# A change to a kernel

A Trainium2 kernel in raw Bass. Each change is traced through the code before it is run; then its result is given, and at the end why.

## The inputs

From the reference program:

~~~python
D_MODEL = 1024
BATCH = 1
SEQ = 256
DEPTH = 1
CHUNK = 64
N_META = 16
BLOCK = math.gcd(N_META, CHUNK)
N_MIXERS = 2
N_LAYERS_A = (DEPTH + N_MIXERS - 1) // N_MIXERS
N_LAYERS_B = DEPTH // N_MIXERS
EPS = 1e-6
D_FF = 2816
A_HEADS = 8
A_DK = D_MODEL // 2 // A_HEADS
A_DV = D_MODEL // A_HEADS
A_CONV = 4
A_QK = A_HEADS * A_DK
A_V = A_HEADS * A_DV
A_COLS = 2 * A_QK + 2 * A_V + 2 * A_HEADS
B_HEADS = 8
B_DK = 128
B_DV = D_MODEL // B_HEADS
B_F = B_HEADS * B_DK
B_I = B_HEADS * B_DV
B_COLS = 2 * B_F + 2 * B_I
DEPTH_2 = 2
HEAD_DIM = 64
N_ATT_HEADS = 8
ATT_WIDTH = N_ATT_HEADS * HEAD_DIM
N_CONV_GROUPS = 8
CONV_WIDTH = 512
MIX_WIDTH = ATT_WIDTH + CONV_WIDTH
IN_COLS = 4 * ATT_WIDTH + 4 * CONV_WIDTH
CONV_K = 3
DILATED_CONFIGS = ((128, 1), (512, 4), (2048, 16))
NUM_BUCKETS = 32
MAX_DISTANCE = 1024
Q_BLOCK = 128
_drawn_inputs = setup_inputs
def setup_inputs(seed=0):
    out = dict(first_inputs(seed))
    for name, value in second_inputs(seed + 1).items():
        if name != "x":
            out[name + "_2"] = value
    return out
def setup_inputs(seed=0):
    import zlib
    import numpy as np
    out = dict(_drawn_inputs(seed))
    spreads = {}
    factors = {'a_conv_b': 3.932, 'rel_bias_2': 3.425, 'post_norm_g_2': 4.11}
    for name, (base, spread) in spreads.items():
        noise = np.random.default_rng([zlib.crc32(name.encode()), seed]).standard_normal(out[name].shape)
        drawn = base * np.exp(spread * noise) if base else spread * noise
        out[name] = __import__('jax').numpy.asarray(drawn.astype(out[name].dtype))
    for name, factor in factors.items():
        out[name] = (out[name] * factor).astype(out[name].dtype)
    return out
~~~

## The kernel

This version passes the check below. Parts that the changes do not touch are left out, as marked.

~~~python
from contextlib import ExitStack
from functools import partial
import numpy as np
import concourse.bass as bass
from concourse import mybir
F32 = mybir.dt.float32
F32R = mybir.dt.float32r
ALU = mybir.AluOpType
ACT = mybir.ActivationFunctionType
AX_X = mybir.AxisListType.X
P = 128
D = 1024
KT = D // P
S = 256
NMETA = 16
T = S + NMETA
DFF = 2816
NF = DFF // P
NH = 8
EPS = 1e-6
# ... lines 21 to 27 left out
V_NG = 0
# ... lines 29 to 37 left out
C_ID = 0
C_ONE = C_ID + 128
C_MASK = C_ONE + 128
# ... lines 41 to 49 left out
def shape_constants():
# ... lines 51 to 62 left out
    mult = (np.abs(rel) <= 64).astype(np.float64) + (rel % 4 == 0) + (rel % 16 == 0)
    lm = np.where(mult > 0, np.log(np.maximum(mult, 1.0)), NEG)
    tab[0:8, 512:1023] = lm[None, :].astype(np.float32)
    return c, tab
class Eng:
    def __init__(self, sem):
        self.sem, self.n, self.ops, self.seen = sem, 0, [], {}
    def wait(self, *marks):
        for m in marks:
            if m is not None and self.seen.get(id(m[0]), 0) < m[1]:
                self.seen[id(m[0])] = m[1]
                self.ops.append((None, m))
    def __call__(self, fn, *after):
        self.wait(*after)
        self.n += 1
        self.ops.append((fn, (self.sem, 1)))
        return (self.sem, self.n)
    def quiet(self, fn, *after):
        self.wait(*after)
        self.ops.append((fn, None))
    def dma(self, fn, mark, *after):
        self.wait(*after)
        self.ops.append((fn, (mark[0], 16)))
        return mark
    def replay(self, eng):
        for fn, m in self.ops:
            if fn is None:
                eng.wait_ge(m[0], m[1])
            elif m is None:
# ... lines 92 to 94 left out
def build(nc, xT, wst, wada, vec, cst, tab, rb, outT):
    ctx = ExitStack()
    with ctx:
        def sb(name, shape, dt=F32, c=ctx):
            return c.enter_context(nc.sbuf_tensor(name, shape, dt))
        def sem(name):
            return ctx.enter_context(nc.semaphore(name))
        NRAW, NW, NADR = 5, 5, 3
        raw = sb("raw", [P, NRAW, CH])
        w1 = sb("w1", [P, NW, CH], F32R)
        w2 = sb("w2", [P, NW, CH], F32R)
        hT = sb("hT", [P, KT, T])
        u1 = sb("u1", [P, KT, T], F32R)
# ... lines 108 to 114 stand in the diff
        gh = sb("gh", [P, 24])
        cact = sb("cact", [P, KT])
        mod = sb("mod", [P, 48])
        G2 = sb("G2", [P, 2, KT])
        GP2 = sb("GP2", [P, 2, KT])
        sst = sb("sst", [P, 4])
        rst = sb("rst", [P, 4])
        eps3 = sb("eps3", [P, 4])
        Bt = sb("Bt", [P, NH, 384])
        ps = ctx.enter_context(nc.psum_tensor("ps", [P, 8, 512], F32))
        se = {k: sem("s_" + k) for k in ("pe", "act", "dve", "pool")}
        pe, act, dve, pool = (Eng(se[k]) for k in ("pe", "act", "dve", "pool"))
        sp = Eng(None)
        s_raw = [sem(f"s_raw{i}") for i in range(NRAW)]
        s_ada = [sem(f"s_ada{i}") for i in range(NADR)]
        s_in = [sem(f"s_in{i}") for i in range(6)]
        s_x = [sem(f"s_x{i}") for i in range(4)]
        s_out, s_msk = sem("s_out"), sem("s_msk")
        ident = cs[:, C_ID:C_ID + 128]
        ones = cs[:, C_ONE:C_ONE + 128]
        drt = nc.dram_tensor("bias_rows", [NH, 512], F32)
        m_vec = sp.dma(partial(nc.sync.dma_start, vc[:, :], vec), (s_in[2], 16))
        m_x = []
        for q in range(4):
            m_x += 2 * [sp.dma(partial(nc.sync.dma_start, hT[:, 2 * q:2 * q + 2, :], xT[:, 2 * q:2 * q + 2, :]),
                               (s_x[q], 16))]
        m_cst = sp.dma(partial(nc.sync.dma_start, cs[:, 0:C_MASK], cst[:, 0:C_MASK]), (s_in[0], 16))
# ... lines 142 to 144 left out
        def load():
# ... lines 146 to 148 left out
            landed[c] = sp.dma(partial(nc.sync.dma_start, raw[:, c % NRAW, :], wst[c]), m, freed.get(c - NRAW))
        def advance(upto):
            while st["split"] <= min(upto, NCHUNK - 1):
# ... lines 152 to 156 left out
                m = act(partial(nc.scalar.copy, a, r), landed[c], used.get(c - NW))
                split[c] = freed[c] = dve(partial(nc.vector.tensor_tensor, b, r, a.bitcast(F32), ALU.subtract),
                                          m, landed[c], used.get(c - NW))
# ... lines 160 to 168 left out
        free = {b: None for b in range(8)}
# ... lines 170 to 174 left out
        def tile_products(out, c, kt, x1, x2, first, last, mark):
            o = (kt % 8) * P
            a, b = w1[:, c % NW, o:o + P], w2[:, c % NW, o:o + P]
            pe.quiet(partial(nc.tensor.matmul, out, a, x1, start=first, stop=False))
            pe.quiet(partial(nc.tensor.matmul, out, a, x2, start=False, stop=False))
            f = partial(nc.tensor.matmul, out, b, x1, start=False, stop=last)
# ... lines 181 to 183 left out
        def head(x1, x2, n, high, low, order=range(KT), hook=None, nb=HB):
# ... lines 185 to 187 left out
            if high is um1:
                warm(5)
            for i, kt in enumerate(order):
# ... lines 191 to 194 left out
                for b, c in zip(b_, c_):
                    for w in (w1, w2):
                        pe.quiet(partial(nc.tensor.matmul, ps[:, b, 0:n], w[:, c % NW, o:o + P], x1[:, kt, :],
                                         start=i == 0 and w is w1, stop=False))
                pe.wait(low[kt])
                for b, c in zip(b_, c_):
                    f = partial(nc.tensor.matmul, ps[:, b, 0:n], w1[:, c % NW, o:o + P], x2[:, kt, :], start=False,
                                stop=i == KT - 1)
                    if i < KT - 1:
                        pe.quiet(f)
                    else:
                        m = pe(f)
                        done_chunk(c, m)
                        ready.append((b, m))
        def block(x1, x2, n, mid=None):
            if ready:
                return ready.pop(0)
            b = take()
            c = chunk()
            pe.wait(free[b])
            for kt in range(KT):
                if mid and kt == KT - 2:
                    mid()
                m = tile_products(ps[:, b, 0:n], c, kt, x1[:, kt, :], x2[:, kt, :], kt == 0, kt == KT - 1,
# ... lines 219 to 238 stand in the diff
                    end = t % 8 == 7 or kt == n_k - 1
                    m = tile_products(ps[:, b, 0:n], c, t, x1[:, kt, :], x2[:, kt, :], kt == 0, kt == n_k - 1, end)
                    if t % 8 == 7:
                        done_chunk(c, m)
                    t += 1
                evac(j, b, m)
# ... lines 245 to 247 left out
        def ada_load():
# ... lines 249 to 251 left out
            ada_land[k] = sp.dma(partial(nc.sync.dma_start, adr[:, k % NADR, :], wada[k]),
                                 (s_ada[k % NADR], 16 * (k // NADR + 1)), ada_used.get(k - NADR))
        def ada_step(acc, guard=None):
# ... lines 255 to 257 left out
            a, w, c = acc[:, 1024 * third:1024 * third + 1024], sb_adr[k // 24][:, k % NADR, :], cact[:, kt:kt + 1]
            if kt == 0:
                m = dve(partial(nc.vector.tensor_scalar, a, w, c, None, ALU.mult), ada_land[k], m_cact, guard)
            else:
                m = dve(partial(nc.vector.scalar_tensor_tensor, a, w, c, a, ALU.mult, ALU.add), ada_land[k],
                        acc_m[third])
            ada_used[k] = acc_m[third] = m
# ... lines 265 to 273 stand in the diff
            for _ in range(count):
                pe.quiet(partial(nc.tensor.matmul, ps[:, 4, 0:128], ones, ones, start=True, stop=True))
        def fill(count):
            for _ in range(min(count, len(ad_q))):
                l, n, b, f = ad_q.pop(0)
                if n == 0:
                    pe.wait(free[b], *acc_m.values())
                if n < 23:
                    pe.quiet(f)
                else:
                    ad["done"] = (l, b, pe(f))
# ... lines 285 to 334 stand in the diff
            if ad_q:
# ... lines 336 to 356 stand in the diff
                    a = act(partial(nc.scalar.copy, u1[:, k, 0:n], tmp[:, i, 0:n]), m, ustate["use"])
                    out.append((k, i, a, None))
                else:
                    a = act(partial(nc.scalar.activation, u1[:, k, 0:n], tmp[:, i, 0:n], ACT.Identity,
                                                                  bias=shift(k)), m, ustate["use"])
                    out.append((k, i, a, shift(k)))
# ... lines 363 to 371 stand in the diff
                m = dve(partial(nc.vector.tensor_tensor, u2[:, k, 0:n], tmp[:, i, 0:n],
                                                        u1[:, k, 0:n].bitcast(F32), ALU.subtract), a)
            else:
                m = dve(partial(nc.vector.scalar_tensor_tensor, u2[:, k, 0:n], tmp[:, i, 0:n], s,
                                                               u1[:, k, 0:n].bitcast(F32), ALU.add,
                                                               ALU.subtract), a)
            tmpr[i] = m
            um[k] = m
        def sums_of(n, off, h_marks, np_=5):
            q, sl = {}, {}
            for k in range(KT):
                if k:
                    i = sl[k] = state["sqi"] % 4
                    state["sqi"] += 1
# ... lines 386 to 404 stand in the diff
        m_eps = pool(partial(nc.gpsimd.memset, eps3[:, :], -0.5))
        m_sst = pool(partial(nc.gpsimd.memset, sst[:, :], 1.0))
        dve.wait(m_sst)
        m_th = act(partial(nc.scalar.activation, tmp[:, 0, 0:8], vc[:, V_C:V_C + 8], ACT.Tanh, scale=0.5), m_vec)
        m_t = dve(partial(nc.vector.scalar_tensor_tensor, tmp[:, 1, 0:8], tmp[:, 0, 0:8], 1.0, vc[:, V_C:V_C + 8],
                                                         ALU.add, ALU.mult), m_th, m_vec)
        m_cact = dve(partial(nc.vector.tensor_scalar, cact[:, :], tmp[:, 1, 0:8], 0.5, None, ALU.mult), m_t)
        for i, g in enumerate((1, 5)):
            m_gh = dve(partial(nc.vector.tensor_scalar, gh[:, 8 * i:8 * i + 8],
# ... lines 414 to 419 stand in the diff
        tb, brow = ygf[0:32, 0:1024], ygf[0:8, 1088:1600]
        m_sel = sp.dma(partial(nc.sync.dma_start, cs[0:8, C_SEL:NCONST], cst[0:8, C_SEL:NCONST]), (s_in[1], 16))
        m_msk = sp.dma(partial(nc.sync.dma_start, cs[:, C_MASK:C_EH + 64], cst[:, C_MASK:C_EH + 64]),
                       (s_msk, 16))
        m_tb = sp.dma(partial(nc.sync.dma_start, tb, tab), (s_in[3], 16))
        m_rb = sp.dma(partial(nc.sync.dma_start, rbs[:, :], rb), (s_in[4], 16))
        def bias_rows():
# ... lines 427 to 429 left out
            m = free[b] = dve(partial(nc.vector.tensor_tensor, brow, ps[0:8, b, 0:512], tb[0:8, 512:1024],
                                                              ALU.add), m)
            dst = bass.AP(tensor=drt, offset=0, ap=[[512, NH], [1, 512]])
            return m, sp.dma(partial(nc.sync.dma_start, dst, brow), (s_in[5], 16), m)
        def bias_tile(h, w):
# ... lines 435 to 441 stand in the diff
            sb_acc[n] = sb(f"acc_{n}", [P, 3072], F32, fx)
            sb_adr.append(sb(f"adr_{n}", [P, NADR, CH], F32, fx))
            hf = sb(f"hf_{n}", [P, 2, n], F32, fx)
            si = sb(f"si_{n}", [P, 2, n], F32, fx)
            fx.close()
            x1, x2 = u1[:, :, 0:n], u2[:, :, 0:n]
# ... lines 448 to 450 left out
            acc = sb_acc[n]
            act.wait(guard)
            dve.wait(guard)
            sp.wait(guard)
# ... lines 455 to 462 left out
            head(x1, x2, n, um1, um, nb=2 if n == T else HB)
            for j in range(NF):
                i = j % 2
                if j:
                    ada_step(acc)
                if j == 8 and n == T:
                    br_m.update(zip("md", bias_rows()))
                bg, mg = block(x1, x2, n)
                s = free[bg] = act(partial(nc.scalar.activation, si[:, i, :], ps[:, bg, 0:n], ACT.Silu), mg, hfr[i])
                bu, mu = block(x1, x2, n)
                m = free[bu] = dve(partial(nc.vector.tensor_tensor, hf[:, i, :], si[:, i, :], ps[:, bu, 0:n],
                                                                   ALU.mult), s, mu, hfr[i])
                pend.append((j, m))
                if len(pend) > 1:
# ... lines 477 to 510 stand in the diff
                if k:
                    add(k - 1)
            free[6] = mul[KT - 1]
            add(KT - 1)
            return [res[k] for k in range(KT)]
        def vg(i):
            return lambda k: vc[:, V_NG + 8 * i + k:V_NG + 8 * i + k + 1]
        hm = m_x
        r = sums_of(T, 0, hm)
# ... lines 520 to 528 stand in the diff
        qk = sb("qk", [P, 8, T], F32, ax)
        vT = sb("vT", [P, 2, T], F32, ax)
        Vs = sb("Vs", [P, 3, NH, P], F32, ax)
        Wt = sb("Wt", [P, 2, 416], F32, ax)
        SW = sb("SW", [P, 2, 416], F32, ax)
        og = sb("og", [P, NH, S], F32, ax)
        y1 = sb("y1", [P, NH, S], F32R, ax)
        y2 = sb("y2", [P, NH, S], F32R, ax)
        g8 = sb("g8", [8, 6, T], F32, ax)
        rows = sb("rows", [8, 5, S], F32, ax)
        acol = sb("acol", [P, 3, 8], F32, ax)
        ax.close()
        numT = yg
        m_ffn = (pe.sem, pe.n)
# ... lines 543 to 545 left out
        x1, x2 = u1[:, :, :], u2[:, :, :]
        mz = dve(partial(nc.vector.memset, zp[:, :, 0:3], 0.0))
        act.wait((dve.sem, dve.n))
        head(x1, x2, T, um1, um)
        b, m = block(x1, x2, T)
        gi, fx_, t1, t2, Fc, on = (g8[:, i, :] for i in range(6))
        m_gi = dve(partial(nc.vector.tensor_scalar, gi, ps[0:8, b, 0:T], vc[0:8, V_GB:V_GB + 1], None, ALU.add), m)
        m_f0 = free[b] = dve(partial(nc.vector.tensor_copy, fx_, ps[32:40, b, 0:T]), m)
        cw = lambda tap, j: vc[:, V_CW + 8 * tap + j:V_CW + 8 * tap + j + 1]
# ... lines 555 to 559 left out
        def v_transpose(h, mv):
# ... lines 561 to 563 left out
            for j, (a, e) in enumerate(tok_tiles(T)):
# ... lines 565 to 572 left out
        def log_gates(stage):
            if stage == 0:
                m = dve(partial(nc.vector.tensor_scalar, fx_, fx_, vc[0:8, V_GB + 1:V_GB + 2], None, ALU.add), m_f0)
                gm["ab"] = act(partial(nc.scalar.activation, t1, fx_, ACT.Abs), m)
            elif stage == 1:
                m = act(partial(nc.scalar.activation, t2, t1, ACT.Exp, scale=-1.0), gm["ab"])
                gm["l"] = act(partial(nc.scalar.activation, t1, t2, ACT.Ln, bias=cs[0:8, C_ONE:C_ONE + 1]), m)
            elif stage == 2:
# ... lines 581 to 617 left out
        for j, (a, e) in enumerate(tok_tiles(T)):
            mt = pe(partial(nc.tensor.transpose, ps[0:e - a, 5, 8 * j:8 * j + 8], t1[:, a:e],
# ... lines 620 to 623 left out
        mk = cs[:, C_MASK:C_MASK + 272]
        swr, wtr, numm = [None, None], [None, None], {}
        COL = [(0, 0, 256, 128), (256, 112, 256, 128), (400, 240, 256, 16)]
        swm, yw = {}, {}
# ... lines 628 to 652 left out
        def sums_over_keys(h):
# ... lines 654 to 660 left out
            for j, (o, ta, te, np_) in enumerate(COL):
                md = pe(partial(nc.tensor.matmul, ps[0:8, 7, S * half + ta:S * half + te],
                                cs[0:np_, C_EH + 8 * h:C_EH + 8 * h + 8], SW[0:np_, i, o:o + te - ta],
                                start=h % nh_ == 0 and j == 0, stop=h % nh_ == nh_ - 1 and j == 2,
                                skip_group_check=True))
# ... lines 666 to 668 left out
        def denominators(half, md):
            np_ = nh_ * (half + 1)
            r = rows[0:np_, 2 + half, :]
            m = free[7] = act(partial(nc.scalar.activation, r, ps[0:np_, 7, S * half:S * half + S], ACT.Abs), md)
            if half:
                m = dve(partial(nc.vector.tensor_copy, rows[0:nh_, 3, :], rows[0:nh_, 4, :]), m)
            else:
                m = dve(partial(nc.vector.tensor_copy, rows[0:nh_, 4, :], r), m)
            m = dve(partial(nc.vector.tensor_tensor, r, r, rows[0:np_, 1, :], ALU.max), m, m_em)
            return dve(partial(nc.vector.reciprocal, r, r), m)
        def output(h, m_r):
            bb, half = 4 + h % 2, h // nh_
            np_ = nh_ * (half + 1)
            mb = pe(partial(nc.tensor.matmul, ps[:, bb, 0:S], cs[0:np_, C_SEL + 128 * h:C_SEL + 128 * h + 128],
                            rows[0:np_, 2 + half, :], start=True, stop=True), m_r, free[bb])
            m = free[bb] = dve(partial(nc.vector.scalar_tensor_tensor,
                numT[:, h, 0:S], numT[:, h, 0:S], 0.5, ps[:, bb, 0:S], ALU.mult, ALU.mult), mb, numm[h])
            m = dve(partial(nc.vector.scalar_tensor_tensor,
                og[:, h, :], og[:, h, :], 1.0, numT[:, h, 0:S], ALU.add, ALU.mult), m, ogm[h])
            a = act(partial(nc.scalar.copy, y1[:, h, :], og[:, h, :]), m)
            pend_y.append((h, a))
            yw1[h] = a
            if len(pend_y) > 1:
                low_y()
        def low_y():
            h, a = pend_y.pop(0)
            yw[h] = dve(partial(nc.vector.tensor_tensor, y2[:, h, :], og[:, h, :], y1[:, h, :].bitcast(F32),
                                ALU.subtract), a)
        pend_y, yw1 = [], {}
# ... lines 698 to 717 left out
        ygm = {}
        def last_outputs(i):
            if i == 3:
                output(4, m_r1)
                output(5, m_r1)
            elif 4 <= i < 6:
# ... lines 724 to 750 stand in the diff
            sg = sb(f"sg{l}", [P, 4, S], F32, lx)
            Sb = sb(f"Sb{l}", [P, 2, 2, S], F32, lx)
            PT = sb(f"PT{l}", [P, 2, 2, S], F32, lx)
            st_ = sb(f"st{l}", [P, 2, 6], F32, lx)
            at = sb(f"at{l}", [P, 2, S], F32, lx)
            cu = sb(f"cu{l}", [P, S + 2], F32, lx)
            cw_ = sb(f"cw{l}", [P, 5, S], F32, lx)
            m1 = sb(f"m1{l}", [P, 8, S], F32R, lx)
            m2 = sb(f"m2{l}", [P, 8, S], F32R, lx)
            lx.close()
            pool.wait((pe.sem, pe.n))
            g = (pe.sem, pe.n)
            act.wait(g)
            dve.wait(g)
            act.wait((dve.sem, dve.n))
            dve.wait((act.sem, act.n))
            x1, x2 = u1[:, :, 0:S], u2[:, :, 0:S]
            qm, ex, nrm, ptm, mx, mx1 = {}, {}, {}, {}, {}, {}
            head(x1, x2, S, um1, um)
            for j in range(8):
                b, m = block(x1, x2, S)
# ... lines 772 to 774 left out
            for c4 in range(4):
                c = chunk()
                for kk in range(2):
                    kt = 2 * c4 + kk
                    a, bw = w1[:, c % NW, 512 * kk:512 * kk + 512], w2[:, c % NW, 512 * kk:512 * kk + 512]
                    for tt in range(2):
                        for n_, (xx, ww) in enumerate(((x1, a), (x1, bw), (x2, a))):
                            f = (partial(nc.tensor.matmul,
                                ps[:, 5 + tt, :], xx[:, kt, 128 * tt:128 * tt + 128], ww,
                                start=kt == 0 and n_ == 0, stop=kt == 7 and n_ == 2))
                            end = tt == 1 and n_ == 2 and kk == 1
# ... lines 786 to 791 left out
            def silu2(dst, b, m, w, wr=None):
                a = act(partial(nc.scalar.activation, w, ps[:, b, 0:S], ACT.Tanh, scale=0.5), m, wr)
                q = free[b] = dve(partial(nc.vector.scalar_tensor_tensor, dst, w, 1.0, ps[:, b, 0:S], ALU.add,
                                                                         ALU.mult), a)
                return q
            def scores(h):
# ... lines 798 to 804 left out
                dve.wait(ms, sbr[i], br_m["w"])
# ... lines 806 to 822 left out
            def transposes(h):
                i = h % 2
                pe.wait(free[5], nrm[h])
                for j in range(2):
                    for t in range(2):
                        mt = pe(partial(nc.tensor.transpose,
# ... lines 829 to 834 left out
            def values(h):
# ... lines 836 to 841 left out
                if hp:
                    k = h // 2
                    dve.wait(mx.get(k - 2))
# ... lines 845 to 847 left out
            def split_mix(k, src, m):
                a = act(partial(nc.scalar.copy, m1[:, k, :], src), m)
                mx1[k] = a
                mx[k] = pool(partial(nc.gpsimd.tensor_tensor, m2[:, k, :], src, m1[:, k, :].bitcast(F32),
                                     ALU.subtract), a)
                return mx[k]
# ... lines 854 to 860 left out
            first = [2 * h for h in range(NH)]
            for at_ in range(21):
                if at_ - 6 in first:
                    values(first.index(at_ - 6))
                if at_ - 4 in first:
                    transposes(first.index(at_ - 4))
                if at_ - 2 in first:
                    weights2(first.index(at_ - 2))
                if at_ in first:
                    scores(first.index(at_))
# ... lines 871 to 876 left out
                b, m = block(x1, x2, S)
# ... lines 878 to 881 left out
                cwt = lambda tap: vc[:, V_CW2 + 12 * l + 4 * tap + j:V_CW2 + 12 * l + 4 * tap + j + 1]
                if part == 0:
                    cm["u"] = free[b] = act(partial(nc.scalar.copy, cw_[:, 0, :], ps[:, b, 0:S]), m, cm.get("cu"))
                elif part == 1:
                    cm["cu"] = free[b] = dve(partial(nc.vector.tensor_tensor, cu[:, 1:S + 1], cw_[:, 0, :],
                                                     ps[:, b, 0:S], ALU.mult), m, cm["u"], cm.get("t"))
                    m = dve(partial(nc.vector.tensor_scalar, cw_[:, 1, :], cu[:, 0:S], cwt(0), None, ALU.mult),
                            cm["cu"])
                    m = dve(partial(nc.vector.scalar_tensor_tensor, cw_[:, 1, :], cu[:, 1:S + 1], cwt(1),
                                    cw_[:, 1, :], ALU.mult, ALU.add), m)
                    cm["t"] = dve(partial(nc.vector.scalar_tensor_tensor, cw_[:, 1, :], cu[:, 2:S + 2], cwt(2),
                                          cw_[:, 1, :], ALU.mult, ALU.add), m)
                elif part == 2:
                    cm["b"] = free[b] = dve(partial(nc.vector.scalar_tensor_tensor, cw_[:, 2, :], cw_[:, 1, :], 0.5,
                                                    ps[:, b, 0:S], ALU.mult, ALU.mult), m, cm["t"], cm.get("x"))
                else:
                    dve.wait(cm.get("p"))
                    wr = silu2(cw_[:, 3, :], b, m, cw_[:, 4, :], wr)
                    m = cm["p"] = pool(partial(nc.gpsimd.tensor_tensor, cw_[:, 2, :], cw_[:, 2, :], cw_[:, 3, :],
                                               ALU.mult), wr, cm["b"])
# ... lines 902 to 912 stand in the diff
        sp.wait(m)
        with nc.Block() as blk:
            @blk.sync
            def _(e):
                sp.replay(e)
            @blk.tensor
# ... lines 919 to 929 left out
def kernel(x, meta_tokens, norm_gains, ffn_w_in, ffn_w_out, a_w_in, a_conv_w, a_conv_b, a_gate_b, a_w_out,
# ... lines 931 to 935 left out
    def cols(w):
        w = A(w)
        n = w.shape[1] // P
        return w.reshape(KT, P, n, P).transpose(2, 1, 0, 3).reshape(n, P, CH)
    def tiles(w):
        w = A(w)
        k = w.shape[0] // P
        t = w.reshape(k, P, KT, P).transpose(2, 0, 1, 3).reshape(k * KT // 8, 8, P, P)
        return t.transpose(0, 2, 1, 3).reshape(-1, P, CH)
    def ffn_chunks(i):
        g = cols(A(ffn_w_in)[0, i])
# ... lines 947 to 949 left out
    gate = np.zeros((D, P), np.float32)
# ... lines 951 to 953 left out
    qkv = np.stack([cols(aw[:, 0:1024]), cols(aw[:, 1024:2048])], 1).reshape(16, P, CH)
    parts += [cols(gate), qkv, cols(aw[:, 2048:3072]), tiles(A(a_w_out)[0])]
    parts += ffn_chunks(1)
    for l in range(2):
        w = A(w_in_2)[l]
        parts.append(cols(w[:, 0:1024]))
        parts.append(w[:, 1024:1536].reshape(4, 2, P, 512).transpose(0, 2, 1, 3).reshape(4, P, CH))
        parts.append(cols(w[:, 1536:2048]))
        q = cols(w[:, 2048:4096]).reshape(4, 4, P, CH)
        parts.append(np.stack([q[0], q[2], q[1], q[3]], 1).reshape(16, P, CH))
        parts.append(tiles(A(w_out_2)[l]))
    wst = np.ascontiguousarray(np.concatenate(parts, 0))
    wada = np.ascontiguousarray(A(w_ada_2).reshape(2 * KT, P, 3, CH).transpose(0, 2, 1, 3).reshape(NADA, P, CH))
    def col(v):
# ... lines 968 to 986 left out
~~~

## The check

Each version is built for the chip and then run in the instruction-level simulator with its race detector on. The run must end, and the outputs must be finite and agree with the reference within bounds. A version can fail by a data race, a semaphore race, a deadlock, NaN or inf, wrong values, a read of memory that it has not written, or a refusal by the build. The simulator fills memory that was never written with NaN and refuses most reads of bytes that still belong to an earlier tile. The race detector takes semaphore waits and drains, with what follows from them, as order. Queue order serves between TensorE's matmuls and transposes, except in the row-tile case below; on another engine it does not order a compute instruction's write after an earlier compute instruction's read, whatever the distance. It also counts as data races, when nothing orders them, two engines on one PSUM bank and 32-partition quadrant, reads included; two matmuls from different row tiles of one tiling mode into one bank and quadrant; and two Pool instructions in which different Q7 cores both read or both write the same 16 partitions, the cores being counted from each operand's start partition. A wait on an engine's compute instruction covers its earlier compute instructions. Most reads of SBUF or PSUM bytes last written under another tensor's name are refused, padding included.

## Change 1, to the kernel above

~~~diff
--- before.py
+++ after.py
@@ -108,7 +108,13 @@
         u2 = sb("u2", [P, KT, T], F32R)
         yg = sb("yg", [P, KT, T])
         sq = sb("sq", [P, 4, T])
-        sqa = sb("sqa", [P, T])
+        sqa = sb("sqa", [P, 3, T])
+        sqg = sb("sqg", [P, 2, T])
+        hyg = sb("hyg", [P, 2, T])
+        wts = sb("wts", [P, 12])
+        sums = sb("sums", [P, 12])
+        msh = sb("msh", [P, 4])
+        rst2 = sb("rst2", [P, 4])
         tmp = sb("tmp", [P, 4, T])
         vc = sb("vc", [P, NVEC])
         cs = sb("cs", [P, NCONST])
@@ -219,20 +225,20 @@
                                   kt == KT - 1)
             done_chunk(c, m)
             return b, m
-        def row_of_tiles(n_out, n_k, x1, x2, n, evac, after):
+        def row_of_tiles(n_out, n_k, x1, x2, n, evac, after, paired=True):
             t = 0
             c = None
             if n_k == KT:
                 head(x1, x2, n, *after)
                 for j in range(n_out):
-                    evac(j, *block(x1, x2, n, partial(early_sums, n) if j == n_out - 1 else None))
+                    evac(j, *block(x1, x2, n, partial(early_sums, n, paired) if j == n_out - 1 else None))
                 return
             for j in range(n_out):
                 b = take()
                 pe.wait(free[b])
                 for kt in range(n_k):
                     if j == n_out - 1 and kt == n_k // 2:
-                        early_sums(n)
+                        early_sums(n, paired)
                     pe.wait(after[kt] if j == 0 else None)
                     if t % 8 == 0:
                         c = chunk()
@@ -265,9 +271,9 @@
             if ad["load"] % 24:
                 ada_load()
         def ada_sums(l, acc):
-            b = 5
+            b = 4
             for n in range(24):
-                ad_q.append((l, n, b, partial(nc.tensor.matmul, ps[:, b, n:n + 1], acc[:, 128 * n:128 * n + 128],
+                ad_q.append((l, n, b, partial(nc.tensor.matmul, ps[:, b, 256 + n:257 + n], acc[:, 128 * n:128 * n + 128],
                                               ones[:, 0:1], start=True, stop=True)))
         def warm(count):
             pe.wait(free[4], m_cst)
@@ -285,50 +291,89 @@
         def ada_bias():
             if "done" in ad:
                 l, b, m = ad.pop("done")
-                free[b] = mod_m[l] = dve(partial(nc.vector.tensor_tensor, mod[:, 24 * l:24 * l + 24], ps[:, b, 0:24],
+                free[b] = mod_m[l] = dve(partial(nc.vector.tensor_tensor, mod[:, 24 * l:24 * l + 24], ps[:, b, 256:280],
                                                  vc[:, V_BADA + 24 * l:V_BADA + 24 * l + 24], ALU.add), m, m_vec)
         ad_q = []
         mod_m = {}
-        sqr = [None] * 4
-        state = {"rms": None, "sqi": 0}
+        sqr, sgr, hyr = [None] * 4, [None] * 2, [None] * 2
+        state = {"sqi": 0}
         def tok_tiles(n):
             return [(0, 128), (128, 256)] + ([(256, 272)] if n == T else [])
-        def column_sums(src, n, first, last, *after):
-            pe.wait(*after, free[7] if first else None)
-            tt = tok_tiles(n)
+        def sum_tiles(n):
+            return [(16, 144), (144, 272), (0, 16)] if n == T else [(0, 128), (128, 256)]
+        SUM_Y, SUM_G, SUM_C = (0, 2, 4), (1, 3, 5), (0, 1, 2)
+        def column_sums(bank, src, n, w, cols, first, last, *after):
+            pe.wait(*after, free[bank] if first else None)
+            tt = sum_tiles(n)
+            nw = w[1] - w[0]
             for j, (a, e) in enumerate(tt):
-                f = partial(nc.tensor.matmul, ps[0:e - a, 7, j:j + 1], src[:, a:e], ones[:, 0:1],
-                            start=(first and j == 0), stop=last, skip_group_check=True)
+                f = partial(nc.tensor.matmul, ps[0:e - a, bank, cols[j]:cols[j] + nw], src[:, a:e],
+                            wts[:, w[0]:w[1]], start=(first and j == 0), stop=last, skip_group_check=True)
                 m = pe(f) if j == len(tt) - 1 else pe.quiet(f)
-            state["sum"] = m
             return m
-        def square_beside(src, n, k, after):
-            i = state["sqi"] % 4
+        W_ONE, W_TWO = (0, 1), (1, 2)
+        def evac_tile(src, n, off, k, gain, gw, after, paired):
+            i, i2 = state["sqi"] % 4, state["sqi"] % 2
             state["sqi"] += 1
+            h, y = hT[:, k, off:off + n], yg[:, k, 0:n]
+            to_yg = partial(nc.scalar.mul, y, src, gain)
             if k == 0:
-                state["sqa"] = act(partial(nc.scalar.activation, sqa[:, 0:n], src, ACT.Square), after,
-                                   state.get("sqa_read"))
-                return
-            q = act(partial(nc.scalar.activation, sq[:, i, 0:n], src, ACT.Square), after, sqr[i])
-            if k < KT - 1:
-                sqr[i] = state["sqa"] = pool(partial(nc.gpsimd.tensor_tensor, sqa[:, 0:n], sqa[:, 0:n],
-                                                     sq[:, i, 0:n], ALU.add), q, state["sqa"])
+                state["ya"] = act(partial(nc.scalar.activation, sqa[:, 0, 0:n], src, ACT.Square), after,
+                                  state.get("early"))
+                if paired:
+                    state["ga"] = act(partial(nc.scalar.activation, sqa[:, 1, 0:n], src, ACT.Square, scale=gain))
+                my = act(to_yg, after)
+                if paired:
+                    state["ca"] = dve(partial(nc.vector.tensor_tensor, sqa[:, 2, 0:n], y, h, ALU.mult), my,
+                                      state.get("early"))
+            elif k < KT - 1:
+                q = act(partial(nc.scalar.activation, sq[:, i, 0:n], src, ACT.Square), after, sqr[i])
+                sqr[i] = state["ya"] = pool(partial(nc.gpsimd.tensor_tensor, sqa[:, 0, 0:n], sqa[:, 0, 0:n],
+                                                    sq[:, i, 0:n], ALU.add), q, state["ya"])
+                if paired:
+                    q = act(partial(nc.scalar.activation, sqg[:, i2, 0:n], src, ACT.Square, scale=gain), sgr[i2])
+                    sgr[i2] = state["ga"] = pool(partial(nc.gpsimd.tensor_tensor, sqa[:, 1, 0:n], sqa[:, 1, 0:n],
+                                                         sqg[:, i2, 0:n], ALU.add), q, state["ga"])
+                my = act(to_yg, after)
+                if paired:
+                    c = dve(partial(nc.vector.tensor_tensor, hyg[:, i2, 0:n], y, h, ALU.mult), my, hyr[i2])
+                    hyr[i2] = state["ca"] = dve(partial(nc.vector.tensor_tensor, sqa[:, 2, 0:n], sqa[:, 2, 0:n],
+                                                        hyg[:, i2, 0:n], ALU.add), c, state["ca"])
             else:
+                q = act(partial(nc.scalar.activation, sq[:, i, 0:n], src, ACT.Square), after, sqr[i])
                 if ad_q:
-                    fill(1)
+                    fill(2)
                 else:
                     warm(2)
-                sqr[i] = column_sums(sq[:, i, :], n, False, True, q)
-        def early_sums(n):
-            state["sqa_read"] = column_sums(sqa, n, True, False, state["sqa"])
+                c = None
+                if paired:
+                    sqr[i] = column_sums(7, sq[:, i, :], n, gw, SUM_Y, False, True, q)
+                    c = dve(partial(nc.vector.scalar_tensor_tensor, hyg[:, i2, 0:n], src, gain, h, ALU.mult,
+                                    ALU.mult), q, hyr[i2])
+                    hyr[i2] = state["sum_c"] = column_sums(5, hyg[:, i2, :], n, W_TWO, SUM_C, False, True, c)
+                else:
+                    sqr[i] = column_sums(7, sq[:, i, :], n, W_ONE, SUM_Y, False, True, q)
+                state["sum"] = sqr[i]
+                my = act(to_yg, after, c)
+            return my
+        def early_sums(n, paired):
+            m = column_sums(7, sqa[:, 0, :], n, W_ONE, SUM_Y, True, False, state["ya"])
+            if paired:
+                column_sums(7, sqa[:, 1, :], n, W_ONE, SUM_G, False, False, state["ga"])
+                m = column_sums(5, sqa[:, 2, :], n, W_TWO, SUM_C, True, False, state["ca"])
+            state["early"] = m
+        def spread(bank, n, col, m):
+            for j, (a, e) in enumerate(sum_tiles(n)):
+                mm = pe(partial(nc.tensor.matmul, ps[:, bank, a:e], col[0:e - a, j:j + 1].broadcast_to([e - a, P]),
+                                cs[0:e - a, C_ID:C_ID + e - a], start=True, stop=True), m, free[bank])
+            return mm
         def rms_broadcast(n):
-            tt = tok_tiles(n)
+            tt = sum_tiles(n)
             nt = len(tt)
-            m = dve(partial(nc.vector.tensor_scalar, sst[:, 0:2], ps[:, 7, 0:2], 1.0 / D, EPS, ALU.mult, ALU.add),
+            m = dve(partial(nc.vector.tensor_scalar, sst[:, 0:2], ps[:, 7, 0:4:2], EPS, None, ALU.add),
                     state["sum"], state.get("pow"))
             if nt == 3:
-                m = dve(partial(nc.vector.tensor_scalar, sst[0:16, 2:3], ps[0:16, 7, 2:3], 1.0 / D, EPS, ALU.mult,
-                                ALU.add))
+                m = dve(partial(nc.vector.tensor_scalar, sst[0:16, 2:3], ps[0:16, 7, 4:5], EPS, None, ALU.add))
             free[7] = m
             m = state["pow"] = pool(partial(nc.gpsimd.tensor_tensor, rst[:, 0:nt], sst[:, 0:nt], eps3[:, 0:nt],
                                             ALU.pow), m, m_eps, state.get("bc"))
@@ -336,21 +381,64 @@
                 fill(2)
             else:
                 warm(3)
-            for j, (a, e) in enumerate(tt):
-                mm = pe(partial(nc.tensor.matmul, ps[:, 6, a:e], rst[0:e - a, j:j + 1].broadcast_to([e - a, P]),
-                                cs[0:e - a, C_ID:C_ID + e - a], start=True, stop=True), m, free[6])
+            state["bc"] = spread(6, n, rst, m)
             ada_bias()
-            state["bc"] = mm
-            return mm
+            return state["bc"]
+        def rms_pair(n):
+            nt = len(sum_tiles(n))
+            m = dve(partial(nc.vector.tensor_scalar, sst[:, 0:2], ps[:, 7, 0:4:2], EPS, None, ALU.add),
+                    state["sum"], state.get("pow"))
+            if nt == 3:
+                m = dve(partial(nc.vector.tensor_scalar, sst[0:16, 2:3], ps[0:16, 7, 4:5], EPS, None, ALU.add))
+            m1 = state["pow"] = pool(partial(nc.gpsimd.tensor_tensor, rst[:, 0:nt], sst[:, 0:nt], eps3[:, 0:nt],
+                                             ALU.pow), m, m_eps, state.get("bc"))
+            mc = dve(partial(nc.vector.tensor_copy, sums[:, 0:4], ps[:, 7, 0:4]))
+            if nt == 3:
+                mc = dve(partial(nc.vector.tensor_copy, sums[0:16, 4:6], ps[0:16, 7, 4:6]))
+            free[7] = mc
+            mc = dve(partial(nc.vector.tensor_copy, sums[:, 6:8], ps[:, 5, 0:2]), state["sum_c"])
+            if nt == 3:
+                mc = dve(partial(nc.vector.tensor_copy, sums[0:16, 8:9], ps[0:16, 5, 2:3]))
+            free[5] = mc
+            if ad_q:
+                fill(4)
+            else:
+                warm(4)
+            r1 = spread(6, n, rst, m1)
+            rows = [P, P, 16]
+            dve.wait(mc, m1)
+            for j in range(nt):
+                p = rows[j]
+                g, c = SUM_G[j], 6 + SUM_C[j]
+                mt = dve(partial(nc.vector.scalar_tensor_tensor, sst[0:p, j:j + 1], sums[0:p, g:g + 1],
+                                 rst[0:p, j:j + 1], sums[0:p, c:c + 1], ALU.mult, ALU.add))
+            dve.wait(mt)
+            for j in range(nt):
+                p = rows[j]
+                mt = dve(partial(nc.vector.scalar_tensor_tensor, msh[0:p, j:j + 1], sst[0:p, j:j + 1],
+                                 rst[0:p, j:j + 1], msh[0:p, j:j + 1], ALU.mult, ALU.add), state.get("pow2"))
+            mt = dve(partial(nc.vector.tensor_scalar, msh[:, 0:nt], msh[:, 0:nt], EPS, None, ALU.max), mt)
+            m2 = state["pow2"] = pool(partial(nc.gpsimd.tensor_tensor, rst2[:, 0:nt], msh[:, 0:nt], eps3[:, 0:nt],
+                                              ALU.pow), mt, state.get("bc2"))
+            if ad_q:
+                fill(3)
+            else:
+                warm(3)
+            r2 = spread(5, n, rst2, m2)
+            ada_bias()
+            state["bc"], state["bc2"] = r1, r2
+            return r1, r2
         tmpr = [None] * 4
         ustate = {"use": None}
         um, um1 = {}, {}
-        def normalise(n, off, gain, shift, r_mark, h_marks, extra=None):
+        def normalise(n, off, gain, shift, r_mark, h_marks, extra=None, step=None, bank=6):
             out = []
             for k in range(KT):
                 i = k % 4
+                if step:
+                    step(k)
                 m = dve(partial(nc.vector.scalar_tensor_tensor,
-                    tmp[:, i, 0:n], hT[:, k, off:off + n], gain(k), ps[:, 6, 0:n], ALU.mult, ALU.mult),
+                    tmp[:, i, 0:n], hT[:, k, off:off + n], gain(k), ps[:, bank, 0:n], ALU.mult, ALU.mult),
                     r_mark, h_marks[k], tmpr[i], extra)
                 last = m
                 if shift is None:
@@ -363,9 +451,32 @@
                 um1[k] = a
                 if k >= 1:
                     low(out, n)
-            free[6] = last
+            free[bank] = last
             low(out, n)
             return None
+        def add_and_normalise(n, off, ygm, hm, gain, shift, extra=None):
+            r1, r2 = rms_pair(n)
+            mul, res = {}, {}
+            def scaled(k):
+                if k < KT:
+                    mul[k] = dve(partial(nc.vector.tensor_tensor, yg[:, k, 0:n], yg[:, k, 0:n], ps[:, 6, 0:n],
+                                         ALU.mult), r1, ygm[k])
+                    if k == KT - 1:
+                        free[6] = mul[k]
+            def added(k):
+                if k < KT:
+                    eng, e = (dve, nc.vector) if k in (0, 4) else (pool, nc.gpsimd)
+                    res[k] = eng(partial(e.tensor_tensor, hT[:, k, off:off + n], hT[:, k, off:off + n],
+                                         yg[:, k, 0:n], ALU.add), mul[k], hm[k])
+            def step(k):
+                if k == 0:
+                    for kk in range(2):
+                        scaled(kk)
+                        added(kk)
+                scaled(k + 2)
+                added(k + 2)
+            normalise(n, off, gain, shift, r2, res, extra, step, 5)
+            return [res[k] for k in range(KT)]
         def low(out, n):
             k, i, a, s = out.pop(0)
             if s is None:
@@ -386,19 +497,19 @@
                     q[k] = act(partial(nc.scalar.activation, sq[:, i, 0:n], hT[:, k, off:off + n], ACT.Square),
                                h_marks[k], sqr[i])
                     if k < np_:
-                        sqr[i] = acc = pool(partial(nc.gpsimd.tensor_tensor, sqa[:, 0:n], sqa[:, 0:n],
+                        sqr[i] = acc = pool(partial(nc.gpsimd.tensor_tensor, sqa[:, 0, 0:n], sqa[:, 0, 0:n],
                                                     sq[:, i, 0:n], ALU.add), q[k], acc)
                 else:
-                    acc = act(partial(nc.scalar.activation, sqa[:, 0:n], hT[:, 0, off:off + n], ACT.Square),
-                              h_marks[0], state.get("sqa_read"))
+                    acc = act(partial(nc.scalar.activation, sqa[:, 0, 0:n], hT[:, 0, off:off + n], ACT.Square),
+                              h_marks[0])
             m, p = q[np_], sl[np_]
             for k in range(np_ + 1, KT):
                 c = sl[k]
                 m = sqr[p] = dve(partial(nc.vector.tensor_tensor, sq[:, c, 0:n], sq[:, p, 0:n], sq[:, c, 0:n],
                                          ALU.add), q[k], m)
                 p = c
-            state["sqa_read"] = column_sums(sqa, n, True, False, acc)
-            sqr[c] = column_sums(sq[:, c, :], n, False, True, m)
+            state["early"] = column_sums(7, sqa[:, 0, :], n, W_ONE, SUM_Y, True, False, acc, m_wts)
+            state["sum"] = sqr[c] = column_sums(7, sq[:, c, :], n, W_ONE, SUM_Y, False, True, m)
             return rms_broadcast(n)
         for _ in range(3):
             load()
@@ -414,6 +525,15 @@
                                                                 vc[:, V_NG + 8 * g:V_NG + 8 * g + 8],
                                                                 0.5, None, ALU.mult))
         tmpr[0] = tmpr[1] = m_cact
+        dve(partial(nc.vector.memset, wts[:, :], 1.0 / D))
+        m_wts = dve(partial(nc.vector.memset, wts[:, 1:2], 2.0 / D), (dve.sem, dve.n))
+        def gain_weight(stage, g):
+            c = 3 + 2 * stage
+            dve(partial(nc.vector.scalar_tensor_tensor, wts[:, c:c + 1], g, 1.0 / D, g, ALU.mult, ALU.mult),
+                (dve.sem, dve.n))
+            return (c - 1, c + 1)
+        w_ffn = [gain_weight(0, gh[:, 7:8]), gain_weight(1, gh[:, 15:16])]
+        w_mix = [gain_weight(2, vc[:, V_NG + 31:V_NG + 32])]
         pe.wait(m_cst)
         rbs = sb("rbs", [32, 8])
         ygf = yg[:, :, :].rearrange("p k t -> p (k t)")
@@ -435,7 +555,7 @@
             src = bass.AP(tensor=drt, offset=512 * h, ap=[[1, P], [1, 384]])
             return sp.dma(partial(nc.sync.dma_start, Bt[:, h, :], src), (s_in[5], 32 + 16 * h), w)
         br_m = {}
-        def ffn(n, gh_of, guard, hm, off):
+        def ffn(n, gh_of, guard, hm, off, gw):
             fx = ExitStack()
             h1 = sb(f"h1_{n}", [P, NF, n], F32R, fx)
             h2 = sb(f"h2_{n}", [P, NF, n], F32R, fx)
@@ -477,34 +597,24 @@
                     finish()
             ustate["use"] = mu
             finish()
-            act.wait(br_m["d"])
+            act.wait(br_m["d"], m_gh)
             def evac(j, b, mk):
-                square_beside(ps[:, b, 0:n], n, j, mk)
                 if j < 3:
                     ada_step(acc)
                 if j == 5:
                     ada_sums(0 if n == T else 1, acc)
-                    fill(7)
-                free[b] = ygm[j] = act(partial(nc.scalar.mul, yg[:, j, 0:n], ps[:, b, 0:n], gh_of(j)), mk, m_gh)
+                    fill(15)
+                free[b] = ygm[j] = evac_tile(ps[:, b, 0:n], n, off, j, gh_of(j), gw, mk, True)
             ygm = {}
             row_of_tiles(KT, NF, h1, h2, n, evac, hmk)
-            return add_back(n, off, ygm, hm)
-        def add_back(n, off, ygm, hm, sums=False, last=False):
+            return ygm
+        def add_back(n, off, ygm, hm):
             r = rms_broadcast(n)
-            fill(12)
             res, mul = {}, {}
             def add(k):
-                eng, e = (pool, nc.gpsimd) if (sums or last) and k in (1, 3, 5) else (dve, nc.vector)
+                eng, e = (pool, nc.gpsimd) if k in (1, 3, 5) else (dve, nc.vector)
                 res[k] = eng(partial(e.tensor_tensor, hT[:, k, off:off + n], hT[:, k, off:off + n],
                                      yg[:, k, 0:n], ALU.add), mul[k], hm[k])
-                if sums:
-                    i = state["sqi"] % 4
-                    state["sqi"] += 1
-                    q = act(partial(nc.scalar.activation, sq[:, i, 0:n], hT[:, k, off:off + n], ACT.Square),
-                            res[k], sqr[i])
-                    if k == 0:
-                        warm(6)
-                    sqr[i] = column_sums(sq[:, i, :], n, k == 0, k == KT - 1, q)
             for k in range(KT):
                 mul[k] = dve(partial(nc.vector.tensor_tensor, yg[:, k, 0:n], yg[:, k, 0:n], ps[:, 6, 0:n],
                                      ALU.mult), r, ygm[k])
@@ -520,9 +630,10 @@
         advance(1)
         dve.wait(m_vec)
         normalise(T, 0, vg(0), None, r, hm)
-        hm = ffn(T, lambda j: gh[:, j:j + 1], None, hm, 0)
-        r = sums_of(T, 0, hm)
-        normalise(T, 0, vg(2), None, r, hm)
+        dve(partial(nc.vector.tensor_copy, msh[:, 0:3], sst[:, 0:3]))
+        ygm = ffn(T, lambda j: gh[:, j:j + 1], None, hm, 0, w_ffn[0])
+        hm = add_and_normalise(T, 0, ygm, hm, vg(2), None)
+        m_G = {}
         ax = ExitStack()
         zp = sb("zp", [P, 2, T + 3], F32, ax)
         cv = sb("cv", [P, 2, T], F32, ax)
@@ -724,27 +835,28 @@
                 output(i + 2, m_r1)
             elif i == 6:
                 low_y()
-        def evac_mix(gain):
+        def evac_mix(gain, gw, ygm, paired=True):
             def evac(j, b, mk_):
-                square_beside(ps[:, b, 0:S], S, j, mk_)
-                free[b] = ygm[j] = act(partial(nc.scalar.mul, yg[:, j, 0:S], ps[:, b, 0:S], gain(j)), mk_)
+                free[b] = ygm[j] = evac_tile(ps[:, b, 0:S], S, 16, j, gain(j), gw, mk_, paired)
             return evac
-        row_of_tiles(KT, KT, y1, y2, S, evac_mix(vg(3)), (yw1, yw, range(KT), last_outputs))
-        hm = add_back(S, 16, ygm, hm, sums=True)
-        r = rms_broadcast(S)
-        normalise(S, 16, vg(4), None, r, hm)
+        row_of_tiles(KT, KT, y1, y2, S, evac_mix(vg(3), w_mix[0], ygm), (yw1, yw, range(KT), last_outputs))
+        hm = add_and_normalise(S, 16, ygm, hm, vg(4), None)
         guard = (pe.sem, pe.n)
-        hm = ffn(S, lambda j: gh[:, 8 + j:9 + j], guard, hm, 16)
-        def layer(l, hm):
+        ygm = ffn(S, lambda j: gh[:, 8 + j:9 + j], guard, hm, 16, w_ffn[1])
+        def layer_gains(l):
             dve.wait(mod_m[l])
             m_G = dve(partial(nc.vector.scalar_tensor_tensor,
                 G2[:, l, :], mod[:, 24 * l + 8:24 * l + 16], 1.0, vc[:, V_PRE + 8 * l:V_PRE + 8 * l + 8],
                 ALU.add, ALU.mult))
             m_G = dve(partial(nc.vector.tensor_tensor,
                 GP2[:, l, :], mod[:, 24 * l + 16:24 * l + 24], vc[:, V_POST + 8 * l:V_POST + 8 * l + 8], ALU.mult))
-            r = sums_of(S, 16, hm) if l == 0 else rms_broadcast(S)
-            normalise(S, 16, lambda k: G2[:, l, k:k + 1], lambda k: mod[:, 24 * l + k:24 * l + k + 1], r, hm,
-                      m_G)
+            return m_G, gain_weight(3, GP2[:, l, 7:8]) if l == 0 else None
+        def layer(l, ygm, hm):
+            hm = add_and_normalise(S, 16, ygm, hm, lambda k: G2[:, l, k:k + 1],
+                                   lambda k: mod[:, 24 * l + k:24 * l + k + 1], m_G[l][0])
+            if l == 0:
+                m_G[1] = layer_gains(1)
+            ygm = {}
             lx = ExitStack()
             qk = sb(f"qk{l}", [P, 8, S], F32, lx)
             Vt = sb(f"Vt{l}", [P, 2, 512], F32, lx)
@@ -902,11 +1014,13 @@
                     cm["x"] = None
                     todo.append(partial(split_conv, j, m))
             ustate["use"] = (pe.sem, pe.n)
-            row_of_tiles(KT, KT, m1, m2, S, evac_mix(lambda j: GP2[:, l, j:j + 1]),
-                         (mx1, mx, (0, 1, 2, 4, 5, 6, 7, 3)))
-            return add_back(S, 16, ygm, hm, sums=l == 0, last=l == 1)
-        hm = layer(0, hm)
-        hm = layer(1, hm)
+            row_of_tiles(KT, KT, m1, m2, S, evac_mix(lambda j: GP2[:, l, j:j + 1], m_G[l][1], ygm, l == 0),
+                         (mx1, mx, (0, 1, 2, 4, 5, 6, 7, 3)), l == 0)
+            return ygm, hm
+        m_G[0] = layer_gains(0)
+        ygm, hm = layer(0, ygm, hm)
+        ygm, hm = layer(1, ygm, hm)
+        hm = add_back(S, 16, ygm, hm)
         for i, (a, e) in enumerate(((0, 3), (3, 6), (6, 8))):
             m = sp.dma(partial(nc.sync.dma_start, outT[:, a:e, :], hT[:, a:e, 16:T]), (s_out, 16 * (i + 1)),
                        *hm[a:e])
~~~

### Trace

1. Hunks in order.
- Allocation: `sqa` becomes [P,3,T]; new `sqg`, `hyg`, `wts`, `sums`, `msh`, `rst2`.
- `row_of_tiles`: passes `paired` to `early_sums`.
- `ada_sums`/`ada_bias`: bank 5 columns 0:24 become bank 4 columns 256:280.
- `column_sums` takes a bank, weights from `wts` and columns; `early_sums` takes `paired`; `evac_tile`, `spread`, `rms_pair` are new; banks 5, 6, 7.
- `normalise`: `step` and `bank`; new `add_and_normalise`.
- `sums_of`: `sqa[:,0]`, `m_wts`.
- `wts` memsets, `gain_weight`.
- `ffn`: `gw`, `fill(15)`, returns `ygm`; `add_back` loses its sums.
- One copy of `sst` into `msh`; the mixer and the layers use `add_and_normalise`; `layer_gains`.

2. Space. Growth is 2·1088 + 2176 + 2176 + 48 + 48 + 16 + 16 = 6656 bytes per partition. `CH`, `NVEC` and `NCONST` are left out, so no total can be formed.

3. First VectorE instructions. Is `wts` ordered? The second memset waits on `(dve.sem, dve.n)`, and so does every `gain_weight`, which also covers `m_gh`. TensorE waits on `m_wts` in `sums_of`. The weights in columns 3, 5 and 7 are written before the `normalise` whose `um` marks TensorE waits on, so they are in place before use. `gw` = (2,4) gives [1/D, g²/D] into columns `cols[j]:cols[j]+2`, matching `SUM_Y` and `SUM_G`.

4. First `rms_broadcast(T)`. Tiles are (16,144), (144,272), (0,16), in bank 7 columns 0, 2, 4. The reads `ps[:,7,0:4:2]` and `ps[0:16,7,4:5]` touch only written columns. `sst[16:128,2]` keeps the 1.0 from `m_sst`. The 1/D factor now comes from `wts`, so the values agree.

5. The `msh` copy: `dve(partial(nc.vector.tensor_copy, msh[:, 0:3], sst[:, 0:3]))`. It carries no wait of its own. The VectorE writes of `sst` precede Pool's pow, then `spread`, then `r_mark`, which `normalise` waits on, so the read is ordered. All 128 partitions of columns 0:3 get written. The contents are mean(h²)+EPS of the input, in T tile order.

6. Accumulation bits. Of an evacuation's sums in bank 7, only the first `early_sums` matmul has `start=True`. The Trainium skill, "PSUM — Partial Sum Buffer", states that this clears the bits of the whole bank on the quadrants written, and that later matmuls without the flag overwrite where the bit is clear. Column 0 is written on 128 partitions; columns 2, 4, then 1, 3, 5 overwrite; the k=7 matmuls add into 0:2, 2:4, 4:6. Bank 5 follows the same pattern with `SUM_C`. `take()` is left out; the fixed use of banks 4 to 7 elsewhere points to banks 0 to 3.

7. `evac_tile` bank sharing. For k<7 only ScalarE reads `src`; VectorE reads `yg` and `hT` behind `my`. For k=7, VectorE reads `src` after `q`, and `my = act(to_yg, after, c)` waits on `c`, so the three accesses are serial and `free[b] = my` covers `c`. Slot reuse: `sqi` rises by one per call, and `sqr`, `sgr`, `hyr` are waited on per slot. `sqa[:,1]` at k=0 has no wait, but the preceding ScalarE instruction waits on `state["early"]`, the last TensorE mark of `early_sums`. In the first FFN it also lies behind TensorE marks.

8. Bank 4. `fill(15)` runs at j=5; then `fill(2)` at k=7 and `fill(4)`, `fill(3)` in `rms_pair`: 15+2+4+3 = 24. `ad_q` is non-empty at each test, so no `warm` runs between entry 23 and `ada_bias`, which sets `free[4]`; the next `warm` waits on it. Each matmul writes its own column, and `start=True` clears bits, not data.

9. `rms_pair` hazards. The write `sst[0:p, j]` follows Pool's read through `dve.wait(mc, m1)`. `spread(5, …)` waits on `free[5] = mc`. The next call's first `sst` write comes after `mt` waits and Pool marks that follow the VectorE reads. The `msh` update waits on `pow2` and lies behind `dve.wait(mt)`. `sums` column indices: g = 1, 3, 5 and c = 6, 7, 8, all copied for the rows used. The races close here.

10. The algebra of `rms_pair`. With h' = h + r1·g·y, mean(h'²) = mean(h²) + r1·(r1·G + C), where G = mean(g²y²) and C = 2·mean(g·y·h). The code computes `sst = sums[g]·rst + sums[c]`, then `msh = sst·rst + msh`. So `msh` is a running mean(h²)+EPS per token, valid as long as token-to-slot mapping is constant.

11. Mapping across T and S. For T, column 0 holds `hT` positions 16..143, column 1 holds 144..271, column 2 holds 0..15. For S with off=16, tile (0,128) is `hT` 16..143 and (128,256) is 144..271. The mapping agrees, so the carry from the first FFN into the mixer, second FFN and layer 0 is consistent. Four `rms_pair` calls go with the first four updates of `hT`; the last update uses `rms_broadcast(S)` with unpaired sums, columns 0 and 2, both written.

12. Is `hT` stable when `evac_tile` reads it? The `added(k)` results precede `normalise`, hence `um`, hence the TensorE marks behind `my`. `added(k)` waits on `mul[k]`, a later VectorE mark that covers the reads of `h`. In `step`, k=0 handles 0, 1, 2, and k=5 handles 7, so `res[k]` exists before `h_marks[k]` is read. `free[6] = mul[7]` and `free[5] = last`.

13. The write of `yg` by `to_yg` after earlier reads. Pool's `added` reads are behind `res`, `normalise` and TensorE. In the mixer `numT = yg`; `output` runs in the head hook, and its `numT` reads precede `y1`, which TensorE waits on before any block mark. `scaled(k)` overwrites `yg[:,k]` after VectorE's own read `c` in `evac_tile`; `r1` follows `sum_c` and `early` on TensorE, which waited on those VectorE marks.

14. `layer_gains`. `m_G[0]` is built after the second `ffn` returns; `mod_m[0]` was set in the first `rms_pair`. `gain_weight(3, GP2[:,0,7:8])` waits on the preceding write; column 9 is inside `wts` [P,12]. `m_G[1]` is built after layer 0's `add_and_normalise`, whose `ada_bias` sets `mod_m[1]`. `extra = m_G[l][0]` covers `G2`. `m_G` inside `layer_gains` is a local name. ScalarE's reads of `GP2` and `mod` follow VectorE marks issued later than the writes.

15. Mixer bank 7 and 5. `denominators` sets `free[7]`, and `early_sums` with `first` waits on it. The lines setting `free[5]` after the gate and attention transposes are left out. In `sums_of` the dropped `sqa_read` wait is harmless, since only the first call remains.

16. Operands. `Square` with `scale=gain` is a [P,1] pointer; the k=7 `scalar_tensor_tensor` has one PSUM tensor input; Pool operands all start at partition 0 in SBUF. `msh[16:128,2]` holds 1.0 for the `max` and pow. `sums[:,0:4]` reads columns 0..3 over 128 partitions, all written.

17. Weighing. No certain fault emerged. Residual risks are SBUF space (6656 bytes more, total unknown), the unseen `free[5]` handling, and rounding in the running `msh`, which is fp32 and small. The riskiest new access is VectorE's read of `src` beside ScalarE at k=7, closed by the wait on `q` and by `my = act(to_yg, after, c)`. The forecast is a pass, with a refusal for space or a race as the next most likely outcomes.

Verdict before the run: it passes the check (chance of passing: 62 in 100).

### Result

The version passed the check. It also gave the right result on a Trainium2 chip.

## Why change 1 passed

A near version failed with a data race:

~~~text
PsumBankConflict: PSUM bank conflict (core 0): Activation READ(ps) and the earlier DVE READ(ps) both use PSUM bank 1, partitions 0-31, and nothing orders them: the earlier instruction is DVE instruction #148 and engine Activation is only synchronized with DVE instructions through #144.
[cut]
~~~

From that version to this one (the hunks that bear on the fault; 5 others are left out):

~~~diff
--- before.py
+++ after.py
@@ -302,31 +302,20 @@
         def sum_tiles(n):
             return [(16, 144), (144, 272), (0, 16)] if n == T else [(0, 128), (128, 256)]
-        SUM_Y, SUM_G, SUM_C = (0, 2, 6), (1, 3, 7), (4, 5, 8)
-        def column_sums(src, n, w, cols, first, last, *after):
-            pe.wait(*after, free[7] if first else None)
+        SUM_Y, SUM_G, SUM_C = (0, 2, 4), (1, 3, 5), (0, 1, 2)
+        def column_sums(bank, src, n, w, cols, first, last, *after):
+            pe.wait(*after, free[bank] if first else None)
             tt = sum_tiles(n)
             nw = w[1] - w[0]
             for j, (a, e) in enumerate(tt):
-                f = partial(nc.tensor.matmul, ps[0:e - a, 7, cols[j]:cols[j] + nw], src[:, a:e],
+                f = partial(nc.tensor.matmul, ps[0:e - a, bank, cols[j]:cols[j] + nw], src[:, a:e],
                             wts[:, w[0]:w[1]], start=(first and j == 0), stop=last, skip_group_check=True)
                 m = pe(f) if j == len(tt) - 1 else pe.quiet(f)
-            state["sum"] = m
             return m
         W_ONE, W_TWO = (0, 1), (1, 2)
-        def tile_sums(src, n, off, k, gain, gw, after, paired):
+        def evac_tile(src, n, off, k, gain, gw, after, paired):
             i, i2 = state["sqi"] % 4, state["sqi"] % 2
             state["sqi"] += 1
-            c = None
-            if paired:
-                h = hT[:, k, off:off + n]
-                if k == 0:
-                    c = state["ca"] = dve(partial(nc.vector.scalar_tensor_tensor, sqa[:, 2, 0:n], src, gain, h, ALU.mult,
-                                              ALU.mult), after, state.get("early"))
-                else:
-                    c = dve(partial(nc.vector.scalar_tensor_tensor, hyg[:, i2, 0:n], src, gain, h, ALU.mult,
-                                    ALU.mult), after, hyr[i2])
-                    if k < KT - 1:
-                        hyr[i2] = state["ca"] = dve(partial(nc.vector.tensor_tensor, sqa[:, 2, 0:n], sqa[:, 2, 0:n],
-                                                            hyg[:, i2, 0:n], ALU.add), c, state["ca"])
+            h, y = hT[:, k, off:off + n], yg[:, k, 0:n]
+            to_yg = partial(nc.scalar.mul, y, src, gain)
             if k == 0:
                 state["ya"] = act(partial(nc.scalar.activation, sqa[:, 0, 0:n], src, ACT.Square), after,
@@ -334,7 +323,10 @@
                 if paired:
                     state["ga"] = act(partial(nc.scalar.activation, sqa[:, 1, 0:n], src, ACT.Square, scale=gain))
-                return c
-            q = act(partial(nc.scalar.activation, sq[:, i, 0:n], src, ACT.Square), after, sqr[i])
-            if k < KT - 1:
+                my = act(to_yg, after)
+                if paired:
+                    state["ca"] = dve(partial(nc.vector.tensor_tensor, sqa[:, 2, 0:n], y, h, ALU.mult), my,
+                                      state.get("early"))
+            elif k < KT - 1:
+                q = act(partial(nc.scalar.activation, sq[:, i, 0:n], src, ACT.Square), after, sqr[i])
                 sqr[i] = state["ya"] = pool(partial(nc.gpsimd.tensor_tensor, sqa[:, 0, 0:n], sqa[:, 0, 0:n],
                                                     sq[:, i, 0:n], ALU.add), q, state["ya"])
@@ -343,20 +335,31 @@
                     sgr[i2] = state["ga"] = pool(partial(nc.gpsimd.tensor_tensor, sqa[:, 1, 0:n], sqa[:, 1, 0:n],
                                                          sqg[:, i2, 0:n], ALU.add), q, state["ga"])
+                my = act(to_yg, after)
+                if paired:
+                    c = dve(partial(nc.vector.tensor_tensor, hyg[:, i2, 0:n], y, h, ALU.mult), my, hyr[i2])
+                    hyr[i2] = state["ca"] = dve(partial(nc.vector.tensor_tensor, sqa[:, 2, 0:n], sqa[:, 2, 0:n],
+                                                        hyg[:, i2, 0:n], ALU.add), c, state["ca"])
             else:
+                q = act(partial(nc.scalar.activation, sq[:, i, 0:n], src, ACT.Square), after, sqr[i])
                 if ad_q:
                     fill(2)
                 else:
                     warm(2)
+                c = None
                 if paired:
-                    sqr[i] = column_sums(sq[:, i, :], n, gw, SUM_Y, False, True, q)
-                    hyr[i2] = column_sums(hyg[:, i2, :], n, W_TWO, SUM_C, False, True, c)
+                    sqr[i] = column_sums(7, sq[:, i, :], n, gw, SUM_Y, False, True, q)
+                    c = dve(partial(nc.vector.scalar_tensor_tensor, hyg[:, i2, 0:n], src, gain, h, ALU.mult,
+                                    ALU.mult), q, hyr[i2])
+                    hyr[i2] = state["sum_c"] = column_sums(5, hyg[:, i2, :], n, W_TWO, SUM_C, False, True, c)
                 else:
-                    sqr[i] = column_sums(sq[:, i, :], n, W_ONE, SUM_Y, False, True, q)
-            return c
+                    sqr[i] = column_sums(7, sq[:, i, :], n, W_ONE, SUM_Y, False, True, q)
+                state["sum"] = sqr[i]
+                my = act(to_yg, after, c)
+            return my
         def early_sums(n, paired):
-            m = column_sums(sqa[:, 0, :], n, W_ONE, SUM_Y, True, False, state["ya"])
+            m = column_sums(7, sqa[:, 0, :], n, W_ONE, SUM_Y, True, False, state["ya"])
             if paired:
-                column_sums(sqa[:, 1, :], n, W_ONE, SUM_G, False, False, state["ga"])
-                m = column_sums(sqa[:, 2, :], n, W_TWO, SUM_C, False, False, state["ca"])
+                column_sums(7, sqa[:, 1, :], n, W_ONE, SUM_G, False, False, state["ga"])
+                m = column_sums(5, sqa[:, 2, :], n, W_TWO, SUM_C, True, False, state["ca"])
             state["early"] = m
         def spread(bank, n, col, m):
@@ -599,6 +605,5 @@
                     ada_sums(0 if n == T else 1, acc)
                     fill(15)
-                free[b] = ygm[j] = act(partial(nc.scalar.mul, yg[:, j, 0:n], ps[:, b, 0:n], gh_of(j)), mk, mc,
-                                       m_gh)
+                free[b] = ygm[j] = evac_tile(ps[:, b, 0:n], n, off, j, gh_of(j), gw, mk, True)
             ygm = {}
             row_of_tiles(KT, NF, h1, h2, n, evac, hmk)
@@ -833,6 +838,5 @@
         def evac_mix(gain, gw, ygm, paired=True):
             def evac(j, b, mk_):
-                mc = tile_sums(ps[:, b, 0:S], S, 16, j, gain(j), gw, mk_, paired)
-                free[b] = ygm[j] = act(partial(nc.scalar.mul, yg[:, j, 0:S], ps[:, b, 0:S], gain(j)), mk_, mc)
+                free[b] = ygm[j] = evac_tile(ps[:, b, 0:S], S, 16, j, gain(j), gw, mk_, paired)
             return evac
         row_of_tiles(KT, KT, y1, y2, S, evac_mix(vg(3), w_mix[0], ygm), (yw1, yw, range(KT), last_outputs))
~~~

The most fragile place is the evacuation of a block's PSUM bank, `src = ps[:, b, 0:n]`, where the change adds a VectorE product beside ScalarE's reads. The deciding rule is in the check: two engines on one bank and quadrant race, reads included. The Trainium skill, "PSUM — Partial Sum Buffer", agrees: a ScalarE read overlapping a VectorE read raised a collision error on trn2.

In the near version, `tile_sums` let VectorE's `scalar_tensor_tensor` read `src` behind `after, state.get("early")` or `after, hyr[i2]`. ScalarE's `Square` read the same `src` behind `after, sqr[i]` or the same `early` mark. Only the final `nc.scalar.mul` waited on `mc`. The message shows this: Activation and DVE both read bank 1, partitions 0-31, with ScalarE synchronized through #144 and the DVE read at #148. The ScalarE side is likely the `Square`; the message does not name it.

In `evac_tile`, for k below 7 only ScalarE reads `src`, and VectorE multiplies `y, h` from SBUF behind `my`. At k=7 VectorE reads `src` behind `q`, and `my = act(to_yg, after, c)` holds ScalarE's next read until `c` is done. `free[b]` takes `my`, so TensorE's reuse of the bank follows all three reads.

The earlier passing kernel's `evac` callbacks read these banks from ScalarE alone.

The trace in hindsight. Step 7 decided it, serialising `q`, `c` and `my` on `src` at k=7 and keeping VectorE off `src` below that; step 17 named that access as the riskiest, and the near version raced on the same ScalarE and VectorE bank sharing. The counts hold: 2176·3 + 48·2 + 16·2 = 6656 bytes and 15+2+4+3 = 24 entries.

Steps 2, 6 and 15 rested on left-out lines: the space total, `take()`, and `free[5]` after the transposes. Step 6's banks 0 to 3 were an inference; the message's bank 1 fits it. The result settles space, the bank 5 ordering as the detector sees it, and the rounding of the running `msh` for these inputs.

To carry over. When a change adds a second engine's read of a matmul's PSUM bank, list every reader of that bank and check that each cross-engine pair is chained by a wait. A shared wait on the matmul's mark does not order two readers against each other.
